# A change to a kernel

A Trainium2 kernel in Tile. Each change is traced through the code before it is run; then its result is given, and at the end why.

## The inputs

From the reference program:

~~~python
D_MODEL = 1024
BATCH = 1
SEQ = 256
DEPTH = 2
GRID_W = 64
CTX_LEN = 256
CHUNK = 128
A_GROUP_DIM = 128
A_GROUPS = D_MODEL // A_GROUP_DIM
D_A = A_GROUPS * A_GROUP_DIM
R_HEADS = 4
R_QK_DIM = D_MODEL // 8
R_V_DIM = D_MODEL // 4
D_RQK = R_HEADS * R_QK_DIM
D_RV = R_HEADS * R_V_DIM
D_IN = 2 * D_A + 2 * D_RQK + 2 * D_RV + 2 * D_MODEL
KV_START = 2 * D_A + D_RQK
KV_END = KV_START + D_RQK + D_RV
ROPE_BASE = 10000.0
MOE_GROUPS = 4
EXPERTS_PER_GROUP = 8
N_EXPERTS = MOE_GROUPS * EXPERTS_PER_GROUP
TOP_K = 2
EXPERT_FF = D_MODEL // 2
MOE_BLOCK = 128
EPS = 1e-6
kernel_name = 'hybrid_sgu_retention_hmoe_dit'
_drawn_inputs = setup_inputs
def setup_inputs(seed: int = 0) -> dict:
    key = jax.random.key(seed)
    ks = jax.random.split(key, 24)
    f32 = jnp.float32
    d = D_MODEL
    def nrm(k, shape, s):
        return jax.random.normal(k, shape, f32) * s
    base_logit = jnp.log(2.0 ** (5.0 + jnp.arange(R_HEADS, dtype=f32)) - 1.0)
    return {
        'x': nrm(ks[0], (BATCH, SEQ, d), 1.0),
        'c': nrm(ks[1], (BATCH, d), 1.0),
        'ctx': nrm(ks[2], (BATCH, CTX_LEN, d), 1.0),
        'c_ctx': nrm(ks[3], (d,), 1.0),
        'w_ada': nrm(ks[4], (DEPTH, d, 6 * d), 0.5 * d ** -0.5),
        'b_ada': nrm(ks[5], (DEPTH, 6 * d), 0.02),
        'g_mix': 1.0 + nrm(ks[6], (DEPTH, d), 0.02),
        'g_ffn': 1.0 + nrm(ks[7], (DEPTH, d), 0.02),
        'w_in': nrm(ks[8], (DEPTH, d, D_IN), d ** -0.5),
        'w_s': nrm(ks[9], (DEPTH, A_GROUPS, CHUNK, CHUNK), CHUNK ** -0.5),
        'b_s': 1.0 + nrm(ks[10], (DEPTH, A_GROUPS, CHUNK), 0.02),
        'g_sgu': 1.0 + nrm(ks[11], (DEPTH, D_A), 0.02),
        'decay_logit': base_logit + nrm(ks[12], (DEPTH, 2, R_HEADS), 0.1),
        'w_pa': nrm(ks[13], (DEPTH, D_A, d), D_A ** -0.5),
        'w_pb': nrm(ks[14], (DEPTH, D_RV, d), D_RV ** -0.5),
        'w_out': nrm(ks[15], (DEPTH, d, d), d ** -0.5),
        'w_group': nrm(ks[16], (DEPTH, d, MOE_GROUPS), d ** -0.5),
        'b_group': nrm(ks[17], (DEPTH, MOE_GROUPS), 0.01),
        'w_erouter': nrm(ks[18], (DEPTH, d, N_EXPERTS), d ** -0.5),
        'b_erouter': nrm(ks[19], (DEPTH, N_EXPERTS), 0.01),
        'w1': nrm(ks[20], (DEPTH, N_EXPERTS, d, EXPERT_FF), d ** -0.5),
        'w3': nrm(ks[21], (DEPTH, N_EXPERTS, d, EXPERT_FF), d ** -0.5),
        'w2': nrm(ks[22], (DEPTH, N_EXPERTS, EXPERT_FF, d), EXPERT_FF ** -0.5),
        'g_final': 1.0 + nrm(ks[23], (d,), 0.02),
    }
def setup_inputs(seed=0):
    import zlib
    import numpy as np
    out = dict(_drawn_inputs(seed))
    spreads = {}
    factors = {'g_mix': 4.774,
     'g_ffn': 3.173,
     'b_s': 5.356,
     'g_sgu': 8.0,
     'b_group': 8.0,
     'b_erouter': 6.847,
     'g_final': 2.905}
    for name, (base, spread) in spreads.items():
        noise = np.random.default_rng([zlib.crc32(name.encode()), seed]).standard_normal(out[name].shape)
        drawn = base * np.exp(spread * noise) if base else spread * noise
        out[name] = jnp.asarray(drawn.astype(out[name].dtype))
    for name, factor in factors.items():
        out[name] = (out[name] * factor).astype(out[name].dtype)
    return out
~~~

## The kernel

This version passes the check below. Parts that the changes do not touch are left out, as marked.

~~~python
import math
from contextlib import ExitStack
import numpy as np
import concourse.bass as bass
import concourse.tile as tile
from concourse import mybir
from concourse.masks import make_identity
from concourse._compat import with_exitstack
F32 = mybir.dt.float32
F32R = mybir.dt.float32r
BF16 = mybir.dt.bfloat16
I32 = mybir.dt.int32
# ... lines 13 to 17 left out
P = 128
D = 1024
KD = D // P
NX = 256
NTOK = 512
# ... lines 23 to 25 left out
GRID_W = 64
EXPERTS = 32
# ... lines 28 to 30 left out
CAP = 64
NBLK = EXPERTS + 16
EPS = 1e-6
# ... lines 34 to 51 left out
):
    nc = tc.nc
    depth = w_in.shape[0]
    V, S, G, T = nc.vector, nc.scalar, nc.gpsimd, nc.tensor
    const = ctx.enter_context(tc.tile_pool(name="const", bufs=1))
# ... lines 57 to 59 left out
    t2 = ctx.enter_context(tc.tile_pool(name="t2", bufs=7))
# ... lines 61 to 68 left out
    def bank():
        return ps.tile([P, 512], F32, tag="mm", name=nm("mm"))
    def t2t(shape=(P, 512), dt=F32):
        return t2.tile(list(shape), dt, tag="t2", name=nm("t2"))
    def a4t(shape=(P, D), dt=F32):
        return a4.tile(list(shape), dt, tag="a4", name=nm("a4"))
    def u4t(shape=(P, D), dt=F32):
        return u4.tile(list(shape), dt, tag="u4", name=nm("u4"))
    def small(shape, dt=F32, tag=None, bufs=2):
        return sm.tile(list(shape), dt, tag=tag, name=nm(tag), bufs=bufs)
# ... lines 79 to 85 left out
    for t in range(4):
        xt = u4t()
        src = x_d[0, t * P:(t + 1) * P] if t < 2 else ctx_d[0, (t - 2) * P:(t - 1) * P]
# ... lines 89 to 96 left out
    ident = const.tile([P, P], F32, name="ident")
    make_identity(nc, ident)
    iota = const.tile([P, P], F32, name="iota")
    G.iota(iota, pattern=[[1, P]], base=0, channel_multiplier=0, allow_small_or_imprecise_dtypes=True)
    after_p = t2t((P, P))
    G.iota(after_p, pattern=[[1, P]], base=0, channel_multiplier=-1, allow_small_or_imprecise_dtypes=True)
    upper = const.tile([P, P], BF16, name="upper")
    V.tensor_scalar(out=upper, in0=after_p, scalar1=0.0, scalar2=None, op0=ALU.is_gt)
# ... lines 105 to 139 left out
        V.tensor_scalar(out=ax, in0=dec, scalar1=-1.0, scalar2=None, op0=ALU.mult)
        V.tensor_tensor(out=ax, in0=ax, in1=dec, op=ALU.min)
        S.activation(yy, ax, AF.Exp)
        V.tensor_scalar(out=ax, in0=yy, scalar1=2.0, scalar2=None, op0=ALU.add)
        V.reciprocal(ax, ax)
        V.tensor_tensor(out=yy, in0=yy, in1=ax, op=ALU.mult)
        V.tensor_tensor(out=ax, in0=yy, in1=yy, op=ALU.mult)
# ... lines 147 to 150 left out
        V.tensor_tensor(out=acc, in0=acc, in1=yy, op=ALU.mult)
        V.tensor_scalar(out=ax, in0=dec, scalar1=0.0, scalar2=None, op0=ALU.min)
        V.scalar_tensor_tensor(out=lgf, in0=acc, scalar=-2.0, in1=ax, op0=ALU.mult, op1=ALU.add)
        V.tensor_scalar(out=lgs[:, 0], in0=lg[:, :, 1], scalar1=-1.0, scalar2=None, op0=ALU.mult)
        V.tensor_scalar(out=lgs[:, 1], in0=lg[:, :, 0], scalar1=float(NX), scalar2=None, op0=ALU.mult)
        V.tensor_scalar(out=lgs[:, 2], in0=lg[:, :, 1], scalar1=float(NX), scalar2=None, op0=ALU.mult)
    def rsqrt(dst, src):
        n = src.shape[-1]
        G.tensor_tensor(out=dst, in0=src, in1=mhalf[:, 0:n], op=ALU.pow)
    def rms_of(ss):
        V.tensor_scalar(out=ss, in0=ss, scalar1=1.0 / D, scalar2=EPS, op0=ALU.mult, op1=ALU.add)
        rs = small([P, 1], tag="rs", bufs=4)
        rsqrt(rs, ss)
        return rs
    def rms_scale(xt):
        junk = t2t((P, D), BF16)
        ss = small([P, 1], tag="ss", bufs=4)
        S.activation(junk, xt, AF.Square, accum_out=ss)
# ... lines 169 to 185 left out
        for _ in range(min(len(background), ticks[0] % 2 if layer[0] else ADA.get(ticks[0], 0))):
# ... lines 187 to 195 left out
        for _ in range(n):
# ... lines 197 to 218 left out
        T.matmul(out, lhsT=sh, rhs=mh, start=first, stop=False)
        T.matmul(out, lhsT=sh, rhs=ml, start=False, stop=False)
        return T.matmul(out, lhsT=sl, rhs=mh, start=False, stop=last)
    coming, ready, taken, layer, units = [], [], [0], [0], []
    def pump(n):
        l = layer[0]
        for _ in range(n):
# ... lines 226 to 238 left out
            if i < 8:
                src = (w1, w3)[i % 2][l, e].rearrange("(a p j) f -> p a j f", p=P, j=2)[:, i // 2]
            else:
                src = w2[l, e].rearrange("(s p) n -> p s n", p=P)[:, c]
# ... lines 243 to 254 left out
        os_ = [bank() for _ in jobs]
# ... lines 256 to 271 left out
    def tok_quarter(jobs, os_, q, first, last, between=None):
# ... lines 273 to 281 left out
        os_ = [bank() for _ in jobs]
# ... lines 283 to 287 left out
        os_ = [bank()[:, 0:256] for _ in jobs]
# ... lines 289 to 292 left out
    def split_act(dst_hi, dst_lo, src, eng=None):
        S.activation(dst_hi, src, AF.Copy)
        (eng or G).tensor_tensor(out=dst_lo, in0=src, in1=dst_hi.bitcast(F32), op=ALU.subtract)
# ... lines 296 to 312 left out
    def ada_first(c):
# ... lines 314 to 326 left out
        def finish(b):
# ... lines 328 to 332 left out
            for i in range(2):
                for v in range(2):
                    src = o2[:, 0:256].rearrange("p (b v j i) -> p b v j i", b=2, v=2, j=2)[:, :, v, :, i].rearrange("p b j -> p j b")
# ... lines 336 to 419 left out
        for hh in range(2):
# ... lines 421 to 457 left out
        for kh, src, cols in ([(kh, w_in, U0 + pc * 256) for pc in range(4) for kh in range(2)]
                              + [(kh, w, c0 + pc * 256) for pc in range(4) for w, c0 in ((w_in, GA0), (w_pa, 0)) for kh in range(2)]):
# ... lines 460 to 468 left out
    for l in range(depth):
        last = l == depth - 1
# ... lines 471 to 476 left out
        def normed(ts):
            r = []
            for t in ts:
                rs = rms_scale(xs[t])
                xx = xs[t]
# ... lines 482 to 519 left out
                        (G if w[2] == "G" else V).tensor_tensor(out=lo_, in0=h, in1=hi.bitcast(F32), op=ALU.subtract)
        if not last:
            xx = normed(range(2))
# ... lines 523 to 561 left out
            for g in range(2):
# ... lines 563 to 565 left out
                if g == 0:
                    for t in range(nt):
                        if t % 2 == 0:
                            part = u4t((P, 2, 512))
# ... lines 570 to 628 left out
        for g in range(2) if last else (1, 0):
            if last:
                os_, _ = tok_wide(tw)
# ... lines 632 to 648 left out
        V.tensor_scalar(out=vr[:, 0:nt], in0=mv[:, 0:nt, 1], scalar1=EPS, scalar2=None, op0=ALU.add)
# ... lines 650 to 662 left out
        for pc in range(4):
            os_, _ = feat_major(fj)
# ... lines 665 to 684 left out
        for pc in range(4):
# ... lines 686 to 689 left out
            os_, _ = feat_major(fj)
# ... lines 691 to 695 left out
            os_, _ = feat_major([(f, yT, 0, nq) for f in range(2)])
# ... lines 697 to 704 left out
        for h in range(HEADS):
# ... lines 706 to 714 left out
            os_, _ = feat_major(qkj)
# ... lines 716 to 731 left out
            vh, vl, yb = u4t((P, 4, DV), F32R), u4t((P, 4, DV), F32R), u4t((P, 4, DV))
            gr = yb[:, 2:4] if last else u4t((P, 4, DV))
            scs = []
            def scores(qk=qk, scs=scs, dself=dself, dcross=dcross):
                for s in range(ns):
                    keys = ((0, dself), (2, dcross)) if s == 0 else ((2, dself),)
                    for j, (k0, dm) in enumerate(keys):
                        o = bank()
                        for kt in range(2):
                            kh, kl = (qk[1][:, part, (k0 + kt) * P:(k0 + kt + 1) * P] for part in range(2))
                            qh, ql = (qk[0][:, part, s * NX:(s + 1) * NX] for part in range(2))
                            mm3(o[:, kt * NX:(kt + 1) * NX], kh, kl, qh, ql, True, True)
                        sc = t2t((P, 2, NX))
                        V.tensor_tensor(out=sc, in0=o.rearrange("p (k n) -> p k n", k=2), in1=dm, op=ALU.mult)
                        scp = u4t((P, 2, 2, NX), F32R)
                        split_act(scp[:, 0], scp[:, 1], sc, V)
                        scs.append(scp)
            def values(scs=scs, yb=yb, vh=vh, vl=vl, gr=gr):
                st = small([P, 4, 6], tag="ost")
                mv = small([P, 4, 2], tag="omv")
                rs = small([P, 4], tag="ors")
                for s in range(ns):
                    kts = range(4) if s == 0 else range(2)
                    o = bank()
                    for tt in range(2):
                        for kt in kts:
                            sh, sl = (scs[2 * s + kt // 2][:, part, kt % 2, tt * P:(tt + 1) * P] for part in range(2))
                            vk = kt if s == 0 else 2 + kt
                            mm3(o[:, tt * DV:(tt + 1) * DV], sh, sl, vh[:, vk], vl[:, vk], kt == 0, kt == kts[-1])
                    for tt in range(2):
                        V.bn_stats(st[:, 2 * s + tt], o[:, tt * DV:(tt + 1) * DV])
                        V.bn_aggr(mv[:, 2 * s + tt], st[:, 2 * s + tt])
                    V.tensor_scalar(out=rs[:, 2 * s:2 * s + 2], in0=mv[:, 2 * s:2 * s + 2, 1], scalar1=EPS, scalar2=None, op0=ALU.add)
                    rsqrt(rs[:, 2 * s:2 * s + 2], rs[:, 2 * s:2 * s + 2])
                    for tt in range(2):
                        t = 2 * s + tt
                        V.scalar_tensor_tensor(out=yb[:, t], in0=o[:, tt * DV:(tt + 1) * DV], scalar=mv[:, t, 0:1], in1=gr[:, t],
                                               op0=ALU.subtract, op1=ALU.mult)
                        S.activation(yb[:, t], yb[:, t], AF.Copy, scale=rs[:, t:t + 1])
            def back(h=h, yb=yb):
                for f in range(2):
                    o = bank()
                    for t in range(nt):
                        T.transpose(o[:, t * P:(t + 1) * P], yb[:, t, f * P:(f + 1) * P], ident)
                    split_act(yT[2 * h + f][0], yT[2 * h + f][1], o[:, 0:nq], V)
            defer(2, scores)
            os_, _ = tok_wide(vgj)
# ... lines 779 to 785 left out
        for pc in range(4):
# ... lines 787 to 789 left out
            for f in range(2):
                if len(sgb) * nq % 1024 == 0:
                    sgt = u4t((P, 1024 // nq, nq))
# ... lines 793 to 796 left out
        for _ in range(ns):
            tls = [u4t((P, 2, 2, NX), F32R) for _ in range(KD // 2)]
# ... lines 799 to 802 left out
        for pc in range(4):
            os_, gate_b = feat_major([(f, yT, 0, nq) for f in range(2)])
            m = [t2t() for _ in range(2)]
# ... lines 806 to 813 left out
        res = []
        for t in range(nt):
            if l == 0:
                rt = u4t()
# ... lines 818 to 820 left out
            res.append(rt)
        split = nt == 4
        h2 = [u4t() for _ in range(nt)]
# ... lines 824 to 831 left out
        def residual(pc, ts, os_, ms):
            cs = slice(pc * 256, (pc + 1) * 256)
            for t, o in zip(ts, os_):
                V.tensor_tensor(out=o, in0=o, in1=ms[t // 2][:, 0], op=ALU.mult)
            for t, o in zip(ts, os_):
                V.tensor_tensor(out=res[t][:, cs], in0=res[t][:, cs], in1=o, op=ALU.add)
            for t, o in zip(ts, os_):
                (G if pc < 3 else V).tensor_tensor(out=h2[t][:, cs], in0=res[t][:, cs], in1=ms[t // 2][:, 1], op=ALU.mult)
            for t, o in zip(ts, os_):
                S.activation(o, res[t][:, cs], AF.Square, accum_out=ssq[:, t, pc:pc + 1])
        def turned(pc, ts):
            o = bank()
            for j, t in enumerate(ts):
                for f in range(2):
                    T.transpose(o[:, (2 * j + f) * P:(2 * j + f + 1) * P], h2[t][:, pc * 256 + f * P:pc * 256 + (f + 1) * P], ident)
            r = t2t()
            n = 2 * len(ts) * P
            S.activation(r[:, 0:n], o[:, 0:n], AF.Copy)
            return r
        def logits(pc, ts, r, o):
            for j, t in enumerate(ts):
                for f in range(2):
                    T.matmul(o[:, t * 36:(t + 1) * 36], lhsT=r[:, (2 * j + f) * P:(2 * j + f + 1) * P], rhs=wr[:, 2 * pc + f],
                             start=(f == 0), stop=(f == 1))
        def route_piece(pc):
            rs_ = [turned(pc, (2 * i, 2 * i + 1)) for i in range(ns)]
            def rest():
                o = bank()
# ... lines 860 to 867 left out
        os_, _ = tok_wide([(mT[t // 2], t % 2 * P, 512) for t in range(nt)])
        for pc in range(2):
            residual(pc, range(nt), [o[:, pc * 256:(pc + 1) * 256] for o in os_], ms[l, pc])
        ms[l, 2] = mod_slices(l, 2, G)
        waiting = []
# ... lines 873 to 875 left out
        os_, _ = tok_major([(mT[t // 2], t % 2 * P) for t in range(nt)])
        residual(2, range(nt), os_, ms[l, 2])
        wts = [take() for _ in range(2)]
        sh2 = []
        for i in range(ns):
            tl = u4t()
            nc.sync.dma_start(tl, ada_d[l][i, 3 * D:4 * D].partition_broadcast(P))
            sh2.append(tl)
        pump(PRE[l][1])
        def out_tile(t, amid=None):
            o = bank()
# ... lines 887 to 894 left out
        def final(t):
            V.tensor_reduce(out=rs4[:, t:t + 1], in_=ssq[:, t], axis=X, op=ALU.add)
            V.tensor_scalar(out=rs4[:, t:t + 1], in0=rs4[:, t:t + 1], scalar1=1.0 / D, scalar2=EPS, op0=ALU.mult, op1=ALU.add)
            rsqrt(rs4[:, t:t + 1], rs4[:, t:t + 1])
        def scaled(t):
            S.activation(h2[t], h2[t], AF.Copy, scale=rs4[:, t:t + 1])
            G.tensor_tensor(out=h2[t], in0=h2[t], in1=sh2[t // 2], op=ALU.add)
        def first_part(t):
            h2h[t] = u4t((P, D), F32R)
            S.activation(h2h[t], h2[t], AF.Copy)
        def second_part(t, eng):
            h2l[t] = u4t((P, D), F32R)
            eng.tensor_tensor(out=h2l[t], in0=h2[t], in1=h2h[t].bitcast(F32), op=ALU.subtract)
# ... lines 908 to 910 left out
        lob = bank()
# ... lines 912 to 918 left out
        for op in ("o0 r o1 R t0 o2 l0 t1 s0 O3 l2 t3 s1 l3" if nt == 4 else "o0 r t0 o1 R l0 t1 l1").split():
# ... lines 920 to 935 left out
        if last:
# ... lines 937 to 940 left out
        if split:
            for t in range(nt):
                first_part(t)
            second_part(0, G)
        lrv, lobv = lr[:, 0:nt], lob[:, 0:nt * 36].rearrange("p (t e) -> p t e", e=36)
        V.tensor_tensor(out=lobv, in0=lobv, in1=lrv, op=ALU.add)
        V.tensor_tensor(out=lobv, in0=lobv, in1=rs4[:, 0:nt, None].to_broadcast([P, nt, 36]), op=ALU.mult)
        V.tensor_tensor(out=lo[:, 0:nt, 0:36].rearrange("p (s t) e -> p s t e", t=2), in0=lobv.rearrange("p (s t) e -> p s t e", t=2),
                        in1=rc[:, 0:ns, None, :].to_broadcast([P, ns, 2, 36]), op=ALU.add)
# ... lines 950 to 960 left out
        V.tensor_tensor(out=goh, in0=iota[:, None, 0:GROUPS].to_broadcast([P, nt, GROUPS]),
                        in1=gf.to_broadcast([P, nt, GROUPS]), op=ALU.is_equal)
        V.tensor_scalar(out=goh, in0=goh, scalar1=-LOW, scalar2=LOW, op0=ALU.mult, op1=ALU.add)
        ein = lr[:, :, 0:EXPERTS]
        V.tensor_tensor(out=ein[:, 0:nt].rearrange("p t (g e) -> p t g e", g=GROUPS),
                        in0=lo[:, 0:nt, 0:32].rearrange("p t (g e) -> p t g e", g=GROUPS),
                        in1=goh[:, :, :, None].to_broadcast([P, nt, GROUPS, PER_GROUP]), op=ALU.add)
# ... lines 968 to 978 left out
        V.tensor_tensor(out=ohs[:, 0:nt], in0=ohp, in1=oh[:, 0:nt, 0], op=ALU.add)
        pp = bank()
        for t in range(nt):
            for s in range(t + 1):
                T.matmul(pp[:, t * EXPERTS:(t + 1) * EXPERTS], lhsT=ones_bf if s < t else upper, rhs=ohs[:, s],
                         start=(s == 0), stop=(s == t))
        pc_ = bank()
        for t in range(nt):
            T.matmul(pc_[:, 0:EXPERTS], lhsT=ones_bf, rhs=ohs[:, t], start=(t == 0), stop=(t == nt - 1))
        if last:
            keep_busy(3)
        far = lob[:, 0:nt * EXPERTS].rearrange("p (t e) -> p t e", e=EXPERTS)
        V.scalar_tensor_tensor(out=far, in0=pp[:, 0:nt * EXPERTS].rearrange("p (t e) -> p t e", e=EXPERTS), scalar=1.0, in1=ohs[:, 0:nt],
                               op0=ALU.add, op1=ALU.mult)
        where = lr[:, :, 0:EXPERTS]
        def slots(e0, n, pm, src, ts):
            V.tensor_tensor(out=pm[:, ts, 0:n * CAP].rearrange("p t (e s) -> p t e s", e=n),
                            in0=iota[:, None, None, 1:CAP + 1].to_broadcast([P, ts.stop - ts.start, n, CAP]),
                            in1=src[:, ts, e0:e0 + n, None].to_broadcast([P, ts.stop - ts.start, n, CAP]), op=ALU.is_equal)
        if split:
            pm = a4t((P, 4, 256), F32R)
            slots(0, 4, pm, far, slice(0, 2))
            slots(0, 4, pm, far, slice(2, 4))
            for t in range(1, nt):
                second_part(t, V)
        else:
            pm = t2t((P, 4, P), F32R)
            slots(0, 2, pm, far, slice(0, nt))
        V.tensor_copy(where[:, 0:nt], far)
        negm = small([P, 4, 1], tag="negm", bufs=1)
        V.tensor_scalar(out=negm[:, 0:nt], in0=gm[:, 0:nt, 0:1], scalar1=-1.0, scalar2=None, op0=ALU.mult)
# ... lines 1010 to 1012 left out
        V.tensor_tensor(out=dex[:, 0:nt], in0=em[:, 0:nt, 1:2], in1=em[:, 0:nt, 0:1], op=ALU.subtract)
        for t in range(nt):
            S.activation(ge, lo[:, t, 32:32 + GROUPS], AF.Exp, bias=negm[:, t], accum_out=gs[:, t])
# ... lines 1016 to 1025 left out
        def dispatch_some(pm, n, xg, hh, o=None, ks=range(4)):
            o = o or bank()
            for k in ks:
                for t in range(nt):
                    T.matmul(o[:, k * n:(k + 1) * n], lhsT=h2[t].rearrange("t (a p j) -> t a j p", p=P, j=2)[:, hh * 2 + k // 2, k % 2], rhs=pm[:, t, 0:n].bitcast(F32),
                             start=(t == 0), stop=(t == nt - 1))
            if ks[-1] == 3:
                S.activation(xg[:, hh * 4:hh * 4 + 4, 0:n], o[:, 0:4 * n].rearrange("p (k n) -> p k n", k=4), AF.Copy)
            return o
        def gather(pm, n, hh, o=None, ts=range(nt)):
            o = o or bank()
            for t in ts:
                for part in range(2):
                    T.matmul(o[0:n, :], lhsT=pm[:, t, 0:n], rhs=(h2l if part else h2h)[t][:, hh * 512:(hh + 1) * 512],
                             start=(t == 0 and part == 0), stop=(t == nt - 1 and part == 1))
            return o
        def gathered(o, n):
            y = t2t()
            V.tensor_copy(y[0:n], o[0:n])
            return y
        def spread(y, n, xg, hh):
            o = bank()
            for k in range(4):
                T.transpose(o[:, k * n:(k + 1) * n], y[0:n].rearrange("n (a p j) -> n a j p", p=P, j=2)[:, k // 2, k % 2], ident[0:n, 0:n])
            S.activation(xg[:, hh * 4:hh * 4 + 4, 0:n], o[:, 0:4 * n].rearrange("p (k n) -> p k n", k=4), AF.Copy)
        def dispatch(pm, n, xg, hh):
            if split:
                spread(gathered(gather(pm, n, hh), n), n, xg, hh)
            else:
                dispatch_some(pm, n, xg, hh)
        def places(base, n):
            pm = t2t((P, 4, P), F32R)
            place(base, n, pm)
            return pm
        def quad_places(q):
            pm = a4t((P, 4, 256), F32R)
            slots(4 * q, 4, pm, where, slice(0, nt))
            return pm
        def quad_tiles():
            return [a4t((P, 4, 256)) for _ in range(2)]
        def quad_block(pm, xq, k, held):
            if k % 2 == 0:
                held.append(bank())
            o = held[-1]
            for t in range(nt):
                for part in range(2):
                    T.matmul(o[:, k % 2 * 256:(k % 2 + 1) * 256],
                             lhsT=(h2l if part else h2h)[t].rearrange("t (a p j) -> t a j p", p=P, j=2)[:, k // 2, k % 2], rhs=pm[:, t],
                             start=(t == 0 and part == 0), stop=(t == nt - 1 and part == 1))
            if k % 2:
                S.activation(xq[k // 4][:, k % 4 - 1:k % 4 + 1], o.rearrange("p (k n) -> p k n", k=2), AF.Copy)
        def pair_places(pr):
            pm = t2t((P, 4, P), F32R)
            slots(2 * pr, 2, pm, where, slice(0, nt))
            return pm
        def combine_parts(pm, n, w, pt=None):
            o = bank()
            for t in range(nt):
                T.transpose(o[0:n, t * P:(t + 1) * P], pm[:, t, 0:n].bitcast(F32), ident)
            pt = t2t((P, NTOK), F32R) if pt is None else pt
            S.activation(pt[0:n, 0:nq], o[0:n, 0:nq], AF.Copy)
            m = n // CAP
            o = bank()
            for t in range(nt):
                T.matmul(o[0:n, 0:2 * m], lhsT=pm[:, t, 0:n], rhs=w(t), start=(t == 0), stop=(t == nt - 1))
            sw = small([P, 2], tag="sw", bufs=3)
            for e2 in range(m):
                for n2 in range(2):
                    V.tensor_reduce(out=sw[n2 * 64:(n2 + 1) * 64, e2:e2 + 1], in_=o[e2 * 64:(e2 + 1) * 64, 2 * e2:2 * e2 + 2], axis=X, op=ALU.add)
            return pt, sw
        def expert(xg, s0, wa, wb, wc, mid=None, after_in=None, after_turn=None, banks=1):
            o = bank()
            for k in range(KD):
                if mid and k in mid:
                    mid[k]()
                x = xg[k // 4][:, k % 4] if type(xg) is list else xg[:, k]
                for h, w in ((0, wb), (1, wa)):
                    T.matmul(o[h * 64:(h + 1) * 64, :], lhsT=x[:, s0:s0 + 64], rhs=w(k), start=(k == 0), stop=(k == KD - 1),
                             tile_position=(0, 64 * h))
            hh = t2t()
            S.activation(hh[0:64], o[64:128, :], AF.Silu)
            V.tensor_tensor(out=hh[0:64], in0=o[0:64, :], in1=hh[0:64], op=ALU.mult)
            if after_in:
                after_in()
            o = bank()
            for s in range(4):
                T.transpose(o[:, s * 64:(s + 1) * 64], hh[0:64, s * P:(s + 1) * P], ident[0:64, 0:64])
            hTt = t2t((P, 4, 64))
            S.activation(hTt, o[:, 0:256].rearrange("p (s n) -> p s n", s=4), AF.Copy)
            if after_turn:
                after_turn()
            o = [bank() for _ in range(banks)]
            for s in range(4):
                for n in range(2):
                    T.matmul(o[n % banks][n * 64:(n + 1) * 64, :], lhsT=hTt[:, s], rhs=wc(s)[:, n * 512:(n + 1) * 512],
                             start=(s == 0), stop=(s == 3), tile_position=(0, 64 * n))
            return [o[n % banks][n * 64:(n + 1) * 64, :] for n in range(2)]
        def weighted(o, e2, sw, ys):
            for n in range(2):
                src, w = o[n], sw[n * 64:(n + 1) * 64, e2:e2 + 1]
                dh, dl = (ys[n][e2 * 64:(e2 + 1) * 64, part] for part in range(2))
# ... lines 1127 to 1137 stand in the diff
            V.tensor_tensor(out=y, in0=o, in1=g2[t // 2][:, hs], op=ALU.mult)
            eng.tensor_tensor(out=res[t][:, hs], in0=res[t][:, hs], in1=y, op=ALU.add)
        def collect(pt, ys, n, eng, which=slice(None)):
            for t, hh in [(t, hh) for t in range(nt) for hh in range(2)][which]:
                gated(collected(pt, ys, n, t, hh), t, hh, eng)
        if split:
            xg = [quad_tiles(), None]
            held0 = [bank() for _ in range(2)]
            for part in range(2):
                for k in range(4):
                    for t in range(nt):
                        T.matmul(held0[k // 2][:, k % 2 * 256:(k % 2 + 1) * 256],
                                 lhsT=(h2l if part else h2h)[t].rearrange("t (a p j) -> t a j p", p=P, j=2)[:, k // 2, k % 2], rhs=pm[:, t],
                                 start=(k % 2 == 0 and t == 0 and part == 0), stop=(k % 2 == 1 and t == nt - 1 and part == 1))
            for k in range(0, 4, 2):
                S.activation(xg[0][0][:, k:k + 2], held0[k // 2].rearrange("p (k n) -> p k n", k=2), AF.Copy)
        else:
            xg = [a4t((P, KD, P)), None]
            dispatch(pm, P, xg[0], 0)
# ... lines 1157 to 1161 left out
        def weights():
# ... lines 1163 to 1168 left out
            wt_ = t2t((P, 4, EXPERTS))
# ... lines 1170 to 1173 left out
            S.activation(wml[:, 0:nt, :, 0], wm[:, 0:nt], AF.Copy)
            V.tensor_tensor(out=wml[:, 0:nt, :, 1], in0=wm[:, 0:nt], in1=wml[:, 0:nt, :, 0].bitcast(F32), op=ALU.subtract)
            V.tensor_copy(cn, pc_[:, 0:EXPERTS])
        cn = small([P, EXPERTS], tag="cn", bufs=1)
        def blocks():
            ov, oe, zero, os2 = (a for a in [t2t((P, 4, EXPERTS))] for a in (a[:, 0], a[:, 1], a[:, 2], a[:, 3]))
            V.tensor_scalar(out=ov, in0=cn, scalar1=float(CAP), scalar2=None, op0=ALU.is_gt)
            for m in range(2, NTOK // CAP):
                V.scalar_tensor_tensor(out=ov, in0=cn, scalar=float(CAP * m), in1=ov, op0=ALU.is_gt, op1=ALU.add)
            V.memset(zero, 0.0)
            V.tensor_tensor_scan(out=oe, data0=ov, data1=zero, initial=0.0, op0=ALU.add, op1=ALU.add)
            V.tensor_tensor(out=os2, in0=oe, in1=ov, op=ALU.subtract)
            ost = small([P, 8], tag="ostart", bufs=1)
            sel = t2t((P, 4, 2, EXPERTS))
# ... lines 1188 to 1194 left out
            V.tensor_scalar(out=isov[:, 0:W], in0=pos[:, 0:W], scalar1=float(CAP), scalar2=None, op0=ALU.is_ge)
# ... lines 1196 to 1199 left out
            for m in range(2, NTOK // CAP):
                V.scalar_tensor_tensor(out=mq[:, 0:W], in0=pos[:, 0:W], scalar=float(CAP * m), in1=mq[:, 0:W], op0=ALU.is_ge, op1=ALU.add)
            rem = small([P, 8], tag="rem", bufs=1)
            V.scalar_tensor_tensor(out=rem[:, 0:W], in0=mq[:, 0:W], scalar=-float(CAP), in1=pos[:, 0:W], op0=ALU.mult, op1=ALU.add)
            blk = small([P, 8], tag="blk", bufs=1)
            V.scalar_tensor_tensor(out=blk[:, 0:W], in0=ost[:, 0:W], scalar=float(EXPERTS - 1), in1=mq[:, 0:W], op0=ALU.add, op1=ALU.add)
            V.tensor_tensor(out=blk[:, 0:W], in0=blk[:, 0:W], in1=efv, op=ALU.subtract)
            V.tensor_tensor(out=blk[:, 0:W], in0=blk[:, 0:W], in1=isov[:, 0:W], op=ALU.mult)
            V.tensor_tensor(out=blk[:, 0:W], in0=blk[:, 0:W], in1=efv, op=ALU.add)
            V.scalar_tensor_tensor(out=oslot[:, 0:W], in0=blk[:, 0:W], scalar=float(CAP), in1=rem[:, 0:W], op0=ALU.mult, op1=ALU.add)
            le = t2t((P, 16, EXPERTS))
# ... lines 1211 to 1213 left out
        def weights_of(pr):
            return lambda t: wml[:, t, 2 * pr:2 * pr + 2].rearrange("p e s -> p (e s)")
        todo, parts, pms = None, [None] * 17, [pm] + [None] * 16
        def slots_of(pr):
            return pms[pr // 2][:, :, pr % 2 * P:(pr % 2 + 1) * P] if split else pms[pr]
        def parts_of(pr):
            parts[pr] = combine_parts(slots_of(pr), P, weights_of(pr), a4t((P, NTOK), F32R) if pr == EXPERTS // 2 - 1 else None)
        held = []
        def blocks_of(q, ks):
            for k in ks:
                quad_block(pms[q], xg[q % 2], k, held)
        for e in range(EXPERTS):
            pr, e2 = divmod(e, 2)
            q, e4 = divmod(e, 4)
            more = pr + 1 < EXPERTS // 2
            more4 = split and q + 1 < EXPERTS // 4
            half = []
            def rest_of_pair():
                dispatch(pms[0], P, xg[0], 1)
                weights()
            def rest_of_quad():
                for k in (6, 7):
                    quad_block(pms[0], xg[0], k, held0)
                weights()
            mids = {2: lambda: [quad_block(pms[0], xg[0], k, held0) for k in (4, 5)], 3: rest_of_quad} if split else {4: rest_of_pair}
            def after_in(e=e, pr=pr, e2=e2, q=q, e4=e4, half=half, todo=todo, more=more, more4=more4):
                if split and q == EXPERTS // 4 - 1:
                    collect(*todo, P, G, (slice(0, 3), slice(3, 6), slice(0, 3), slice(4, 7))[e4])
                elif e2 == 0 and todo:
                    collect(*todo, P, G)
                if last and e == EXPERTS - 1:
# ... lines 1245 to 1247 left out
                if split:
                    if more4 and e4 == 1:
                        blocks_of(q + 1, (0, 1))
                    elif more4 and e4 == 3:
                        parts_of(pr + 1)
                        blocks_of(q + 1, (4,))
                elif more:
                    if xg[1] is None:
                        xg[1] = a4t((P, KD, P))
                    if e2:
                        parts_of(pr + 1)
                    half.append(dispatch_some(pms[pr + 1], P, xg[(pr + 1) % 2], e2, None, range(2)))
            def after_turn(e=e, pr=pr, e2=e2, q=q, e4=e4, half=half, todo=todo, more=more, more4=more4):
                if e == 1:
                    blocks()
                    if last:
                        row_everywhere(g2[0])
                if split:
                    if e4 == 0:
                        parts_of(pr + 1)
                    elif more4:
                        blocks_of(q + 1, ((2,), (3,), (5, 6, 7))[e4 - 1])
                    else:
                        collect(*todo, P, G, (slice(6, 8), slice(3, 4), slice(7, 8))[e4 - 1])
                elif more:
                    dispatch_some(pms[pr + 1], P, xg[(pr + 1) % 2], e2, half[0], range(2, 4))
                if last and e == EXPERTS - 1:
                    keep_busy(2)
            if e == 1:
                for i in range(ns):
                    tl = u4t()
                    if last:
                        nc.sync.dma_start(tl[0:1], ada_d[l][i:i + 1, 5 * D:6 * D])
                    else:
                        nc.sync.dma_start(tl, ada_d[l][i, 5 * D:6 * D].partition_broadcast(P))
                    g2.append(tl)
            pump(12 * (e + 3) - len(units))
            fs = expert_weights(e)
            units[12 * e:12 * e + 12] = [None] * 12
            if e2 == 0 and more and not split:
                pms[pr + 1] = pair_places(pr + 1)
            if e4 == 1 and more4:
                pms[q + 1] = quad_places(q + 1)
                xg[(q + 1) % 2] = quad_tiles()
            if not last and e == EXPERTS - 1:
                routing.close()
                between.enter_context(tc.manual_schedule(engines=ENG3))
                plan(l + 1)
                later.append(1)
                fill(3)
# ... lines 1298 to 1321 stand in the diff
        with tc.If(nov > 0):
            with tc.For_i(0, nov, 1):
                oneh = small([P, 16], tag="oneh", bufs=1)
                V.tensor_scalar(out=oneh, in0=iota[:, 0:16], scalar1=cntr, scalar2=None, op0=ALU.is_equal)
                pick = small([P, 16], tag="pick", bufs=1)
                cur = small([P, 2], tag="cur", bufs=1)
                V.tensor_tensor(out=pick, in0=oneh, in1=bend, op=ALU.mult)
                V.tensor_reduce(out=cur[:, 0:1], in_=pick, axis=X, op=ALU.add)
                cure = small([P, 1], I32, tag="cure", bufs=1)
                V.tensor_copy(cure, cur[:, 0:1])
                sb = small([P, 1], tag="sb", bufs=1)
                V.tensor_scalar(out=sb, in0=cntr, scalar1=float(CAP), scalar2=float(EXPERTS * CAP), op0=ALU.mult, op1=ALU.add)
                base = small([P, 8], tag="base")
                V.tensor_scalar(out=base[:, 0:W], in0=oslot[:, 0:W], scalar1=sb, scalar2=None, op0=ALU.subtract)
                pm = places(base, CAP)
                xo = a4t((P, KD, P))
                for hh in range(2):
                    dispatch(pm, CAP, xo, hh)
                wo = t2t((P, 5, EXPERTS))
                we = wo[:, 4:5]
                V.tensor_scalar(out=we[:, 0], in0=iota[:, 0:EXPERTS], scalar1=cur[:, 0:1], scalar2=None, op0=ALU.is_equal)
                V.tensor_tensor(out=wo[:, 0:nt], in0=wm[:, 0:nt], in1=we.to_broadcast([P, nt, EXPERTS]), op=ALU.mult)
                wc_ = small([P, 4], tag="wcol", bufs=1)
                V.tensor_reduce(out=wc_[:, 0:nt], in_=wo[:, 0:nt], axis=X, op=ALU.add)
                wcl = small([P, 4, 2], F32R, tag="wcl", bufs=1)
                S.activation(wcl[:, 0:nt, 0], wc_[:, 0:nt], AF.Copy)
                V.tensor_tensor(out=wcl[:, 0:nt, 1], in0=wc_[:, 0:nt], in1=wcl[:, 0:nt, 0].bitcast(F32), op=ALU.subtract)
                po, so = combine_parts(pm, CAP, lambda t: wcl[:, t])
                ev = nc.values_load(cure[0:1, 0:1], engines=(mybir.EngineType.SP,), min_val=0, max_val=EXPERTS - 1)
                fs = []
                for wd, m in ((w1, KD), (w3, KD), (w2, 4)):
                    src = wd[l, bass.ds(ev, 1)]
                    q = m // 4
                    src = src.rearrange("o (a p j) n -> p (o a) j n", p=P, j=q)
                    tls = []
                    for i in range(4):
                        tl = u4t((P, q, 1024 // q))
                        nc.sync.dma_start(tl, src[:, i])
                        tls.append(tl)
                    fs.append(lambda k, tls=tls, q=q: tls[k // q][:, k % q])
# ... lines 1362 to 1400 stand in the diff
        'w_pa', 'w_pb', 'w_out', 'w_group', 'b_group', 'w_erouter', 'b_erouter', 'w1', 'w3', 'w2', 'g_final']
def _rotary_table():
    n_freq = DK // 4
    inv = (np.float32(10000.0) ** (-np.arange(n_freq, dtype=np.float32) / np.float32(n_freq))).astype(np.float32)
    rows = NX // GRID_W
    row = np.repeat(np.arange(rows, dtype=np.float32), GRID_W)
    col = np.tile(np.arange(GRID_W, dtype=np.float32), rows)
    ang = np.concatenate([row[:, None] * inv, col[:, None] * inv], axis=-1).T
    co, si = np.cos(ang), np.sin(ang)
    return np.stack([np.concatenate([co, co]), np.concatenate([si, -si])], axis=1).astype(np.float32)
def kernel(**inputs):
    import concourse.bacc as bacc
    from concourse.bass_utils import run_bass_kernel_spmd
    nc = bacc.Bacc("TRN2", target_bir_lowering=False, num_devices=1)
    arrays, args = {}, []
    for name in _INS + ['rotary']:
        a = _rotary_table() if name == 'rotary' else np.ascontiguousarray(inputs[name])
        arrays[f"in_{name}_dram"] = a
        args.append(nc.dram_tensor(f"in_{name}_dram", a.shape, mybir.dt.from_np(a.dtype), kind="ExternalInput").ap())
    args.append(nc.dram_tensor("out_0_dram", (1, NX, D), F32, kind="ExternalOutput").ap())
# ... lines 1421 to 1424 left out
~~~

## The check

Each version is built for the chip and then run in the instruction-level simulator with its race detector on. The run must end, and the outputs must be finite and agree with the reference within bounds. A version can fail by a data race, a semaphore race, a deadlock, NaN or inf, wrong values, a read of memory that it has not written, or a refusal by the build. The simulator fills memory that was never written with NaN and refuses most reads of bytes that still belong to an earlier tile. Tile gives a tile its slot at its first write; tiles of one tag take their slots in the order in which the code first writes them, while other ready work may be reordered; a deadlock over slots is found when the kernel is built. The race detector takes semaphore waits and drains, with what follows from them, as order. Queue order serves between TensorE's matmuls and transposes, except in the row-tile case below; on another engine it does not order a compute instruction's write after an earlier compute instruction's read, whatever the distance. It also counts as data races, when nothing orders them, two engines on one PSUM bank and 32-partition quadrant, reads included; two matmuls from different row tiles of one tiling mode into one bank and quadrant; and two Pool instructions in which different Q7 cores both read or both write the same 16 partitions, the cores being counted from each operand's start partition. A wait on an engine's compute instruction covers its earlier compute instructions. Most reads of SBUF or PSUM bytes last written under another tensor's name are refused, padding included.

## Change 1, to the kernel above

~~~diff
--- before.py
+++ after.py
@@ -1127,11 +1127,25 @@
                 S.activation(dh, src, AF.Copy, scale=w)
                 V.scalar_tensor_tensor(out=dl, in0=src, scalar=w, in1=dh.bitcast(F32), op0=ALU.mult, op1=ALU.subtract)
         g2 = []
-        def collected(pt, ys, n, t, hh):
-            o = bank()
+        def weighted_gated(o, e2, sw, ys):
+            rows = slice(e2 * 64, (e2 + 1) * 64)
+            zs = [t2t()[rows] for _ in range(2)]
+            for n in range(2):
+                V.scalar_tensor_tensor(out=zs[n], in0=o[n], scalar=sw[n * 64:(n + 1) * 64, e2:e2 + 1], in1=g2[0][rows, n * 512:(n + 1) * 512],
+                                       op0=ALU.mult, op1=ALU.mult)
+            for n in range(2):
+                S.activation(ys[n][rows, 0], zs[n], AF.Copy)
+                V.tensor_tensor(out=ys[n][rows, 1], in0=zs[n], in1=ys[n][rows, 0].bitcast(F32), op=ALU.subtract)
+        def collected(pt, ys, n, t, hh, o=None):
+            fresh = o is None
+            o = bank() if fresh else o
             for part in range(2):
-                T.matmul(o, lhsT=pt[0:n, t * P:(t + 1) * P], rhs=ys[hh][0:n, part], start=(part == 0), stop=(part == 1))
+                T.matmul(o, lhsT=pt[0:n, t * P:(t + 1) * P], rhs=ys[hh][0:n, part], start=(fresh and part == 0), stop=(part == 1))
             return o
+        total = {}
+        def total_of(t, hh):
+            total[t, hh] = bank()
+            T.matmul(total[t, hh], lhsT=ident, rhs=res[t][:, hh * 512:(hh + 1) * 512], start=True, stop=False)
         def gated(o, t, hh, eng):
             hs = slice(hh * 512, (hh + 1) * 512)
             y = t2t()
@@ -1298,24 +1312,44 @@
                 later.clear()
                 for i in range(3):
                     ready[i] = ready[i]()
-            o = expert(xg[(q if split else pr) % 2], (e4 if split else e2) * 64, *fs, mids if e == 0 else None, after_in, after_turn,
+            if last and e == EXPERTS - 1:
+                mids = {k: lambda t=t, hh=hh: total_of(t, hh) for k, t, hh in ((3, 0, 0), (5, 0, 1), (6, 1, 0), (7, 1, 1))}
+            o = expert(xg[(q if split else pr) % 2], (e4 if split else e2) * 64, *fs, mids if e in (0, EXPERTS - 1) and (last or e == 0) else None, after_in, after_turn,
                        2 if e == EXPERTS - 1 else 1)
             if e2 == 0:
                 ys = [a4t((P, 2, 512), F32R) for _ in range(2)]
-            weighted(o, e2, parts[pr][1], ys)
+            (weighted_gated if last and not more else weighted)(o, e2, parts[pr][1], ys)
             if e2:
                 todo = (parts[pr][0], ys)
         if last:
             gfin = u4t()
             nc.sync.dma_start(gfin, g_final.partition_broadcast(P))
         keep_busy(6)
-        os_ = {(t, hh): collected(*todo, P, t, hh) for hh in range(2) for t in range(2)}
-        y10 = t2t()
-        S.activation(y10, os_[1, 0], AF.Copy)
-        G.tensor_tensor(out=y10, in0=y10, in1=g2[0][:, 0:512], op=ALU.mult)
-        G.tensor_tensor(out=res[1][:, 0:512], in0=res[1][:, 0:512], in1=y10, op=ALU.add)
-        for t, hh in ((0, 0), (0, 1), (1, 1)):
-            gated(os_[t, hh], t, hh, V)
+        os_ = {(t, hh): collected(*todo, P, t, hh, total.get((t, hh))) for hh in range(2) for t in range(2)}
+        sq = small([P, 2, 2], tag="sq", bufs=1)
+        mean = small([P, 2], tag="mean", bufs=1)
+        bst = small([P, 2, 6], tag="bst", bufs=1)
+        rs2 = small([P, 2], tag="rs2", bufs=1)
+        junk = t2t((P, 512), BF16)
+        def square(t, hh, src):
+            S.activation(junk, src, AF.Square, scale=D ** -0.5, accum_out=sq[:, t, hh:hh + 1])
+        def squares():
+            for hh in range(2):
+                square(0, hh, total[0, hh])
+                V.bn_stats(bst[:, hh], total[1, hh])
+            V.bn_aggr(mean, bst.rearrange("p a b -> p (a b)"))
+            V.scalar_tensor_tensor(out=rs2[:, 1:2], in0=mean[:, 0:1], scalar=mean[:, 0:1], in1=mean[:, 1:2], op0=ALU.mult, op1=ALU.add)
+            V.tensor_tensor(out=rs2[:, 0:1], in0=sq[:, 0, 0:1], in1=sq[:, 0, 1:2], op=ALU.add)
+            V.tensor_scalar(out=rs2, in0=rs2, scalar1=EPS, scalar2=None, op0=ALU.add)
+        if last:
+            squares()
+        else:
+            y10 = t2t()
+            S.activation(y10, os_[1, 0], AF.Copy)
+            G.tensor_tensor(out=y10, in0=y10, in1=g2[0][:, 0:512], op=ALU.mult)
+            G.tensor_tensor(out=res[1][:, 0:512], in0=res[1][:, 0:512], in1=y10, op=ALU.add)
+            for t, hh in ((0, 0), (0, 1), (1, 1)):
+                gated(os_[t, hh], t, hh, V)
         nov = nc.values_load(novi[0:1, 0:1], min_val=0, max_val=16)
         cntr = small([P, 1], tag="cntr", bufs=1)
         V.memset(cntr, 0.0)
@@ -1362,39 +1396,43 @@
                 o = expert(xo, 0, fs[0], fs[1], fs[2])
                 yo = [u4t((P, 2, 512), F32R) for _ in range(2)]
                 weighted(o, 0, so, yo)
-                collect(po, yo, CAP, V)
+                if last:
+                    for (t, hh), to in total.items():
+                        o, y = collected(po, yo, CAP, t, hh), t2t()
+                        V.tensor_tensor(out=y, in0=o, in1=g2[0][:, hh * 512:(hh + 1) * 512], op=ALU.mult)
+                        V.tensor_tensor(out=to, in0=to, in1=y, op=ALU.add)
+                else:
+                    collect(po, yo, CAP, V)
                 V.tensor_scalar(out=cntr, in0=cntr, scalar1=1.0, scalar2=None, op0=ALU.add)
+            if last:
+                squares()
         if not last:
             os_.update(((t, hh), collected(*todo, P, t, hh)) for t in range(2, nt) for hh in range(2))
             keep_busy(5)
-        sq = small([P, 2, 2], tag="sq", bufs=1)
-        junk = t2t((P, 512), BF16)
-        def square(t, hh):
-            S.activation(junk, res[t][:, hh * 512:(hh + 1) * 512], AF.Square, scale=D ** -0.5, accum_out=sq[:, t, hh:hh + 1])
-        def scale_of(t):
-            ss = small([P, 1], tag="ss", bufs=4)
-            V.tensor_scalar(out=ss, in0=sq[:, t, 0:1], scalar1=sq[:, t, 1:2], scalar2=EPS, op0=ALU.add, op1=ALU.add)
-            rs = small([P, 1], tag="rs", bufs=4)
-            rsqrt(rs, ss)
-            return rs
-        for t in range(2):
-            for hh in range(2):
-                square(t, hh)
-        scales = [scale_of(0), None]
-        if not last:
-            xx = [u4t() for _ in range(2)]
-        for t in range(2):
-            if t:
-                scales[1] = scale_of(1)
-            if not last:
-                V.tensor_scalar(out=xx[t], in0=res[t], scalar1=scales[t], scalar2=None, op0=ALU.mult)
-            else:
+        if last:
+            rsqrt(rs2, rs2)
+            for t in range(2):
                 for hh in range(2):
                     hs = slice(hh * 512, (hh + 1) * 512)
-                    V.scalar_tensor_tensor(out=res[t][:, hs], in0=res[t][:, hs], scalar=scales[t], in1=gfin[:, hs], op0=ALU.mult, op1=ALU.mult)
+                    V.scalar_tensor_tensor(out=res[t][:, hs], in0=total[t, hh], scalar=rs2[:, t:t + 1], in1=gfin[:, hs], op0=ALU.mult, op1=ALU.mult)
                     nc.sync.dma_start(out_d[0, t * P:(t + 1) * P, hs], res[t][:, hs])
-        if last:
             routing.close()
+        else:
+            def scale_of(t):
+                ss = small([P, 1], tag="ss", bufs=4)
+                V.tensor_scalar(out=ss, in0=sq[:, t, 0:1], scalar1=sq[:, t, 1:2], scalar2=EPS, op0=ALU.add, op1=ALU.add)
+                rs = small([P, 1], tag="rs", bufs=4)
+                rsqrt(rs, ss)
+                return rs
+            for t in range(2):
+                for hh in range(2):
+                    square(t, hh, res[t][:, hh * 512:(hh + 1) * 512])
+            scales = [scale_of(0), None]
+            xx = [u4t() for _ in range(2)]
+            for t in range(2):
+                if t:
+                    scales[1] = scale_of(1)
+                V.tensor_scalar(out=xx[t], in0=res[t], scalar1=scales[t], scalar2=None, op0=ALU.mult)
         rest_of = [] if last else [lambda t=t, hh=hh, o=os_[t, hh], f=gated: f(o, t, hh, G) for t in (2, 3) for hh in range(2)]
         xs = res
 _INS = ['x', 'c', 'ctx', 'c_ctx', 'w_ada', 'b_ada', 'g_mix', 'g_ffn', 'w_in', 'w_s', 'b_s', 'g_sgu', 'decay_logit',
~~~

### Trace

1. Hunks in order.
 - Hunk 1 adds `weighted_gated` (two `t2` tiles, reads `g2[0]`, writes `ys`). It gives `collected` an optional bank `o` and adds `total_of`, which puts `res` into a "mm" bank through `ident`.
 - Hunk 2 sets `mids` at the last expert of the last layer and selects `weighted_gated` at its last two experts. It accumulates the tail into `total`, and adds small tags `mean`, `bst`, `rs2`. `sq` and `junk` move up, and `squares()` arrives.
 - Hunk 3 makes the overflow loop add into the PSUM totals and repeats `squares()` inside the `If`. The final scaling now reads `total`, and the other layer keeps its old path inside an `else`.

2. Which trips use `weighted_gated`? `more` is `pr + 1 < 16`, false for pr = 15, so e = 30 and e = 31 in the last layer. At e = 30 rows are 0:64, at e = 31 rows are 64:128. Each `zs` writes [64, 512] on those rows and is read only on those rows, so no unwritten partition is touched. `ys[n][rows, 0]` and `[rows, 1]` cover all 128 rows over the two trips, before the `collected` that reads `ys[hh][0:n, part]`.

3. Are the operands legal? For e = 30, n = 1: `in0=o[1]` is PSUM at partition 64, the scalar `sw[64:128, 0:1]` is SBUF at 64, and `in1=g2[0][0:64, ...]` is SBUF at 0. The Trainium skill (VectorE page) says the compiler back end compares SBUF start partitions of `scalar_tensor_tensor`, pointer scalar included, and refuses a mismatch. Taken alone that predicts a refusal. However, `weighted`, which passed this build, issues `V.scalar_tensor_tensor(out=dl, in0=src, scalar=w, in1=dh.bitcast(F32), ...)` with `w` at n*64 and `dh` at e2*64. That is the same opcode, the same memories and the same 64-against-0 mismatch, so this builder accepted exactly this operand form. A small risk remains. Only one tensor input is in SBUF, so the two-SBUF-tensor hang clause does not apply. The following `tensor_tensor` takes `zs[n]` and `ys[n]` on the same rows.

4. Is the gate ready and right? `g2[0]` is loaded at e = 1 into row 0 and `row_everywhere(g2[0])` follows in `after_turn` of e = 1. Its body is left out, yet `gated` already reads all 128 partitions of it. With ns = 1 the gate depends only on the column, so multiplying `ys` before the combine equals multiplying after. Half n of `o` meets columns n*512, and `ys[n]` is used for hh = n.

5. Does `total_of` read a complete `res`? Pair 14 becomes `todo` after e = 29. At e = 30, `elif e2 == 0 and todo: collect(*todo, P, G)` adds it to all four pieces. At e = 31 e2 = 1, so no collect runs. The four `total_of` calls, at k = 3, 5, 6, 7 of e = 31, are traced after those adds, so the tracked RAW dependency puts a wait on G's writes. Pair 15 is added through `collected(..., total.get((t, hh)))`. Each contribution is counted once.

6. Late binding: the comprehension uses `t=t, hh=hh`. The condition `e in (0, EXPERTS - 1) and (last or e == 0)` gives the original dictionary at e = 0, the new one only for last and e = 31, and None otherwise.

7. PSUM flags. `total_of` has `start=True` over [128, 512], the entire bank in all quadrants, setting every bit. `collected` then has `start=False` on both parts. The PSUM page ties the clearing to the bank and quadrant, and no interleaved expert group shares a bank with the totals, so no `start` there clears these bits. Expert matmuls use positions (0, 0) and (0, 64), different column tiles of one row tile. The fp32 identity product followed by F32R products only mixes input formats; accumulation is fp32.

8. Bank count: 8 banks exist; the pool's `bufs` line is left out. At e = 31: the input bank plus four totals make 5. Then the transpose bank, then two output banks while four totals live, make 6 or 7 with overlap. Earlier users finish without needing later PE work. In the overflow loop the four totals stay, and the dispatch, combine, expert and collected banks are short-lived, one or two at once. `keep_busy` is unseen. The baseline tail already took four `os_` banks after the two expert banks. A slot cycle does not show.

9. `t2` has 7 slots. In the last layer `junk` is now held across the loop. There live: `pm`, then `po`, with `hh`, `hTt` or `y`, and `wo` earlier; with `junk` about five. The extra `zs` pair follows `hh` and `hTt`, while the last pair's `pt` is an `a4` tile. In the first layer `junk` is unwritten until after the loop, so it gets no slot earlier. Small growth is 48 + 8 + 8 bytes plus padding.

10. Statistics. `squares` gives row tile 0 the two sums of x²/1024, added, since `scale=D ** -0.5` is squared. Tile 1 gets mean² + variance from two equal 512-element records; `bst` is full before `bn_aggr`. `rs2[:, 0:1]` and `rs2[:, 1:2]` are both written before EPS is added. `rsqrt(rs2, rs2)` uses `mhalf[:, 0:2]`, a width `values` also uses, and G sees SBUF only.

11. Collisions: ScalarE reads `total[0, hh]` while VectorE reads `total[1, hh]`, which are separate tiles and so separate banks. In the overflow, VectorE writes `total[0, hh]` after ScalarE's earlier read. That is a WAR on one tile, ordered by Tile's semaphores. `V.tensor_tensor(out=to, in0=to, in1=y)` has one PSUM input and a 4-byte PSUM output. `y` takes the ungated `yo` times `g2[0]`, correct there.

12. The `If`: `squares()` sits inside `tc.If` after `For_i`, so a taken branch refreshes `rs2`, while an untaken branch keeps the first values. The final V instruction reads `total` with `rs2` and writes `res`, whose earlier PE read is ordered; then the store. `os_` in the first layer still gets fresh banks because `total` is empty. `mean`, `bst` and `rs2` are never touched there, and nothing reads them.

13. Weighing: no certain fault was found. The riskiest new access is the `g2[0]`/`sw` operand pair, closed by the same form in `weighted`. Next come the four long-held banks, whose pool line is unseen. A pass is forecast.

Verdict before the run: it passes the check (chance of passing: 77 in 100).

### Result

The version deadlocked.

~~~text
DeadlockException: Deadlock detected!
Tile t2_3244_15413 (needed by I-15389, BassTileLoopBlock from kernel.py::1357) is waiting for a slot of tag 't2' of pool 't2' (bufs=7); only 1 of that tag's slots is held (by t2_3236_15363), but this control-flow block can't start until as many are free as its body uses.
If the tiles on a line above must be live at the same time, raise bufs= for their tag or give some of them another tag.
  line 1459, in kernel: with tile.TileContext(nc) as tc:
~~~

## Trying a fix

The message names a block at line 1357, tag `t2` with 7 slots, and 1 held. Counted by tile names, t2_3236 is `junk` and t2_3244 is the loop's `pm`. The change writes `junk` in `squares()` before the loop and again after it. The body first-writes nine `t2` tiles: `pm`, `wo`, `pt`, `hh`, `hTt` and four `y`; likely it claims all 7 slots, and 6 are free. Steps 8 and 9 counted only simultaneous lifetimes.

The same slip holds four `mm` banks in `total`, while the body takes eleven: two dispatch, two combine, three expert, four collected. With likely 8 banks, that would block next, if the block needs all its slots free whatever is already held. Nothing of either tag may cross the loop, if the block needs all its slots free whatever is already held: `junk` becomes local to `square`, and each total moves into `res`, already live there, after its statistics.

~~~diff
--- before.py
+++ after.py
@@ -1331,6 +1331,6 @@
         bst = small([P, 2, 6], tag="bst", bufs=1)
         rs2 = small([P, 2], tag="rs2", bufs=1)
-        junk = t2t((P, 512), BF16)
         def square(t, hh, src):
+            junk = t2t((P, 512), BF16)
             S.activation(junk, src, AF.Square, scale=D ** -0.5, accum_out=sq[:, t, hh:hh + 1])
         def squares():
@@ -1344,4 +1344,8 @@
         if last:
             squares()
+            for (t, hh), to in total.items():
+                kept = res[t][:, hh * 512:(hh + 1) * 512]
+                S.activation(kept, to, AF.Copy)
+                total[t, hh] = kept
         else:
             y10 = t2t()
~~~

All seven `t2` slots and all banks can be free when the loop starts. The rebinding makes the overflow addition, the repeated `squares()` and the final scaling read `res`, which holds the completed sums. The copies follow the identity matmuls' reads, and same-bank reads stay ordered. The repeated `squares()` takes fresh `junk` after the loop. Remaining risks are the unseen pool sizes, how the nested `If` reserves slots, and a race or operand refusal hidden by the deadlock. Chance of passing: 80 in 100.

The patched version passed the check.

The run confirms that the patched version passes; it was not run on a chip. The patch cures the fault for the check. The part on `total` was not tested alone and guessed at the `mm` pool line, so "would block next" and "Nothing of either tag may cross the loop" are unproven: the message names only `t2`. That part adds four copies and gives up overflow addition and final scaling from PSUM. Making only `junk` local would be narrower.

## Why change 1 failed

The rule that decides comes from the message: a control-flow block whose body uses none of a tag's held tiles (this loop does not use `junk`) cannot start until as many slots of the tag are free as its body uses, capped at `bufs`. The holder of the one slot cannot let go, because its last write comes after the block that waits. Before the change `junk` was first written after the loop, so it held no slot while the loop waited.

On a chip. The build stops while the instructions are being ordered, so no program exists and nothing reaches a chip.

The trace in hindsight. Step 9 went wrong: "There live: `pm`, then `po`, with `hh`, `hTt` or `y`, and `wo` earlier; with `junk` about five." It saw that `junk` is held across the loop, but compared peak liveness with 7, as if a dynamic block took its slots one tile at a time, as straight code does. The signal was the move of `junk` from after the block to both sides of it. The message states that the block needs its slots before it starts.

Step 8 judged the `mm` banks in the same way, from the few alive at once in the overflow loop, so its "A slot cycle does not show" has no support, though the message does not name that tag. Step 13 carried the error on: it did not count the `t2` slots among the risks and forecast a pass. The patched version keeps the operand pair and passes, so that pair does not stop this check. It no longer holds the banks across the loop, so its run does not settle that risk.

To carry over. When a change makes a tile that is first written before a dynamic loop or `If` have a later use inside or after it, count the tiles of its tag that the body makes, capped at `bufs`, and add the tiles of that tag that are still held when the block is to start. If the sum exceeds `bufs`, the block may never start, even though a hand count of peak liveness inside it would fit. The sum is a warning and not the block's exact demand, so a tag that the message does not name is a suspect, not a proven second fault.
